# A change to a kernel

A Trainium2 kernel in Tile. Each change is traced through the code before it is run; then its result is given, and at the end why.

## The inputs

From the reference program:

~~~python
D_MODEL = 2048
BATCH = 1
SEQ = 512
DEPTH = 1
MIX_WIDTH = D_MODEL
CONV_WIDTH = D_MODEL // 2
CONV_K = 3
ATTN_WIDTH = MIX_WIDTH - CONV_WIDTH
DIFF_HEAD_DIM = 64
N_DIFF_HEADS = ATTN_WIDTH // (2 * DIFF_HEAD_DIM)
DIFF_V_DIM = 2 * DIFF_HEAD_DIM
Q_BLOCK = 128
ROPE_THETA = 10000.0
NORM_EPS = 1e-6
SUBLN_EPS = 1e-5
N_KEYS = 128
N_EXPERTS = N_KEYS * N_KEYS
PEER_HEADS = 8
PEER_KEY_DIM = 256
PEER_HALF = PEER_KEY_DIM // 2
PEER_TOPK = 16
PEER_BLOCK = 128
N_ADA = 6
IN_COLS = 3 * CONV_WIDTH + 3 * ATTN_WIDTH
kernel_name = "hymba_shortconv_diffattn_peer_adaln"
_drawn_inputs = setup_inputs
def setup_inputs(seed: int = 0) -> dict:
    key = jax.random.key(seed)
    ks = jax.random.split(key, 24)
    f32 = jnp.float32
    nrm = lambda k, shape, std: jax.random.normal(k, shape, f32) * std
    gain = lambda k, shape: 1.0 + 0.02 * jax.random.normal(k, shape, f32)
    L, D = DEPTH, D_MODEL
    return {
        "x": nrm(ks[0], (BATCH, SEQ, D), 1.0),
        "c": nrm(ks[1], (BATCH, D), 1.0),
        "positions": jnp.broadcast_to(jnp.arange(SEQ, dtype=jnp.int32), (BATCH, SEQ)),
        "w_ada": nrm(ks[2], (L, D, N_ADA * D), D ** -0.5),
        "b_ada": nrm(ks[3], (L, N_ADA * D), 0.02),
        "norm1_g": gain(ks[4], (L, D)),
        "w_in": nrm(ks[5], (L, D, IN_COLS), D ** -0.5),
        "conv_w": nrm(ks[6], (L, CONV_K, CONV_WIDTH), CONV_K ** -0.5),
        "q_norm_g": gain(ks[7], (L, DIFF_HEAD_DIM)),
        "k_norm_g": gain(ks[8], (L, DIFF_HEAD_DIM)),
        "lambda_q1": nrm(ks[9], (L, DIFF_HEAD_DIM), 0.1),
        "lambda_k1": nrm(ks[10], (L, DIFF_HEAD_DIM), 0.1),
        "lambda_q2": nrm(ks[11], (L, DIFF_HEAD_DIM), 0.1),
        "lambda_k2": nrm(ks[12], (L, DIFF_HEAD_DIM), 0.1),
        "subln_g": gain(ks[13], (L, DIFF_V_DIM)),
        "w_out": nrm(ks[14], (L, MIX_WIDTH, D), MIX_WIDTH ** -0.5),
        "norm2_g": gain(ks[15], (L, D)),
        "w_peer_q": nrm(ks[16], (L, D, PEER_HEADS * PEER_KEY_DIM), D ** -0.5),
        "sub_keys1": nrm(ks[17], (L, N_KEYS, PEER_HALF), PEER_HALF ** -0.5),
        "sub_keys2": nrm(ks[18], (L, N_KEYS, PEER_HALF), PEER_HALF ** -0.5),
        "expert_u": nrm(ks[19], (L, N_EXPERTS, D), D ** -0.5),
        "expert_v": nrm(ks[20], (L, N_EXPERTS, D), PEER_HEADS ** -0.5),
    }
def setup_inputs(seed=0):
    import zlib
    import numpy as np
    out = dict(_drawn_inputs(seed))
    spreads = {}
    factors = {'q_norm_g': 8.0,
     'k_norm_g': 8.0,
     'lambda_q1': 8.0,
     'lambda_k1': 8.0,
     'lambda_q2': 3.508,
     'lambda_k2': 6.457,
     'subln_g': 6.355,
     'norm2_g': 3.893}
    for name, (base, spread) in spreads.items():
        noise = np.random.default_rng([zlib.crc32(name.encode()), seed]).standard_normal(out[name].shape)
        drawn = base * np.exp(spread * noise) if base else spread * noise
        out[name] = __import__('jax').numpy.asarray(drawn.astype(out[name].dtype))
    for name, factor in factors.items():
        out[name] = (out[name] * factor).astype(out[name].dtype)
    return out
~~~

## The kernel

This version passes the check below. Parts that the changes do not touch are left out, as marked.

~~~python
import math
from contextlib import ExitStack
import numpy as np
import concourse.bass as bass
import concourse.tile as tile
from concourse import mybir
from concourse.masks import make_identity
F32 = mybir.dt.float32
F32R = mybir.dt.float32r
BF16 = mybir.dt.bfloat16
I32 = mybir.dt.int32
U32 = mybir.dt.uint32
AF = mybir.ActivationFunctionType
OP = mybir.AluOpType
AX = mybir.AxisListType
PSUM = bass.MemoryType.PSUM
P = 128
T = 512
D = 2048
KC = D // P
NT = T // P
NH = 8
NEXP = 16384
NK = 128
TOPK = 16
CONV = 1024
NORM_EPS = 1e-6
# ... lines 28 to 36 stand in the diff
def _two_pi_parts():
    rest, parts = 2.0 * math.pi, []
    for _ in range(3):
        e = math.floor(math.log2(rest)) - 7
        c = math.floor(rest / 2.0 ** e) * 2.0 ** e
        parts.append(c)
        rest -= c
    parts.append(float(np.float32(rest)))
# ... lines 45 to 59 stand in the diff
        return bass.AP(tensor=ap.tensor, offset=ap.offset, ap=[[0, P]] + list(ap.ap))
    with ExitStack() as ctx:
# ... lines 62 to 68 stand in the diff
        nc.vector.memset(ones, 1.0)
        eps1 = const.tile([P, 1], F32, name="eps1")
        nc.vector.memset(eps1, NORM_EPS)
        eps2 = const.tile([P, 1], F32, name="eps2")
        nc.vector.memset(eps2, SUBLN_EPS)
        modc = const.tile([P, 6, KC], F32, name="modc")
# ... lines 75 to 77 left out
        a_col = const.tile([P, 2, KC], F32, name="a_col")
        gsub = const.tile([P, 1], F32, name="gsub")
        keysT = const.tile([P, 2, P], F32, name="keysT")
        big_ctx = ctx.enter_context(ExitStack())
        big = big_ctx.enter_context(tc.tile_pool(name="big", bufs=1))
        def big_tile(i):
            return big.tile([P, 2, T], F32R, name=f"big{i}")
        pre = ctx.enter_context(ExitStack())
# ... lines 86 to 92 stand in the diff
        def pm():
            return psM.tile([P, T], F32, name="pm")
        with tc.tile_pool(name="vec", bufs=1) as vec:
# ... lines 96 to 114 left out
            nc.tensor.transpose(t_[:, 0:P], vrow, ident)
            nc.vector.tensor_copy(vcol, t_[:, 0:P])
            nc.vector.tensor_scalar(gsub, ccol[:, 40:41], 1.0 - LAM_INIT, None, op0=OP.mult)
            for i, kk in enumerate((sub_keys1, sub_keys2)):
                kr = vec.tile([P, P], F32, name=f"kr{i}")
                nc.sync.dma_start(kr, kk[0])
# ... lines 121 to 132 stand in the diff
                        nc.vector.tensor_scalar(acc, wt[:, k], s, None, op0=OP.mult)
                    else:
                        nc.vector.scalar_tensor_tensor(acc, wt[:, k], s, acc, op0=OP.mult, op1=OP.add)
            t = px()
            for j in range(4):
                nc.tensor.matmul(t[:, j:j + 1], acc[:, j * P:(j + 1) * P], ones[:, 0:1], start=True, stop=True)
            b0 = sec * KC + cq * 4
            nc.vector.tensor_tensor(out=modc[:, sec, cq * 4:cq * 4 + 4], in0=t[:, 0:4],
                                    in1=vcol[:, b0:b0 + 4], op=OP.add)
        def gain_col(n, sec, cq):
            s = slice(cq * 4, cq * 4 + 4)
# ... lines 144 to 150 stand in the diff
                a = xnp.tile([P, D], F32, name=f"xn{i}")
                nc.sync.dma_start(a, x[i * P:(i + 1) * P, :])
                sq = xt.tile([P, D], F32, name="sq", bufs=1)
                ss = xt.tile([P, 2], F32, name="ss")
# ... lines 155 to 184 stand in the diff
        qt = qkt.enter_context(tc.tile_pool(name="qt", bufs=2))
        qT = qk.tile([P, NH, T], F32, name="qT")
        kT = qk.tile([P, NH, T], F32, name="kT")
        vv = qk.tile([P, NT, CONV], F32, name="vv")
        tab = qk.tile([P, 4, NT, 64], F32, name="tab")
# ... lines 190 to 194 left out
        nc.gpsimd.iota(io, pattern=[[1, P]], base=0, channel_multiplier=-1, allow_small_or_imprecise_dtypes=True)
# ... lines 196 to 226 left out
        for i, l in enumerate((lambda_q1, lambda_q2, lambda_k1, lambda_k2)):
            nc.sync.dma_start(lm[:, i], on_all(l[0]))
        nc.vector.tensor_tensor(out=lm[:, 0:2], in0=lm[:, 0:2], in1=lm[:, 2:4], op=OP.mult)
        le = qt.tile([P, 2], F32, name="le", bufs=1)
        nc.vector.tensor_reduce(le, lm[:, 0:2], axis=AX.X, op=OP.add)
# ... lines 232 to 247 stand in the diff
                continue
            s, hg = divmod(g, 2)
            ss = qt.tile([P, NT, 8], F32, name="qss")
            raws = []
            for i in range(NT):
                r = qt.tile([P, 8, 64], F32, name=f"qraw{i}", bufs=1)
                nc.scalar.activation(r, banks[i].rearrange("p (h d) -> p h d", d=64), AF.Copy)
                sq = qt.tile([P, 8, 64], F32, name="qsq")
# ... lines 256 to 260 left out
            dst = (qT, kT)[s]
            for i in range(NT):
# ... lines 263 to 270 left out
                nc.vector.tensor_tensor(out=r, in0=r, in1=m, op=OP.add)
                t = px()
                rf = r.rearrange("p h d -> p (h d)")
                for h in range(4):
                    nc.tensor.transpose(t[:, h * P:(h + 1) * P], rf[:, h * P:(h + 1) * P], ident)
# ... lines 276 to 284 stand in the diff
            os_ = at.tile([P, 2, NT], F32, name="os_")
            for i in range(NT):
                w = (i + 1) * P
                pr, z = [], at.tile([P, 6], F32, name="z")
                for m in range(2):
                    sp = psS.tile([P, T], F32, name="sp")
# ... lines 291 to 296 left out
                    nc.scalar.activation(p_[:, :w], sp[:, :w], AF.Exp, bias=z[:, m:m + 1],
                                         accum_out=z[:, 2 + m:3 + m])
# ... lines 299 to 313 left out
                sq = at.tile([P, P], F32, name="osq")
                nc.scalar.activation(sq, osb[:, i], AF.Square, accum_out=os_[:, 0, i:i + 1])
            nc.scalar.activation(os_[:, 1], os_[:, 0], AF.Sqrt, bias=eps2, scale=1.0 / P)
            nc.vector.reciprocal(os_[:, 1], os_[:, 1])
            t = px()
            for i in range(NT):
                nc.vector.tensor_scalar(osb[:, i], osb[:, i], os_[:, 1, i:i + 1], None, op0=OP.mult)
# ... lines 321 to 327 stand in the diff
                banks = [pm() for _ in range(2)]
                for kq in range(4):
                    ws = weights(w_in, kq * 512, 4, g * CONV + cp * 256, 256)
                    for k in range(4):
                        kk = kq * 4 + k
                        for n2 in range(2):
                            for n, (a, b) in enumerate(PASSES):
                                nc.tensor.matmul(banks[n2], ws[:, a, k, n2 * P:(n2 + 1) * P], hT[kk][:, b],
                                                 start=(kk == 0 and n == 0), stop=(kk == KC - 1 and n == 2))
                for n2 in range(2):
                    if g == 1:
                        cc = at.tile([P, T], F32, name="cc")
                        nc.scalar.activation(cc, banks[n2], AF.Copy)
                        got.append(cc)
                        continue
                    chn = cp * 2 + n2
                    if g == 2:
                        z = at.tile([P, T + 2], F32, name="cz", bufs=1)
                        nc.vector.memset(z[:, 0:2], 0.0)
                        nc.vector.tensor_tensor(out=z[:, 2:], in0=banks[n2], in1=got[n2], op=OP.mult)
                        y = got[n2]
                        nc.vector.tensor_scalar(y, z[:, 0:T], ccol[:, 16 + chn:17 + chn], None, op0=OP.mult)
                        for j in (1, 2):
                            wc = ccol[:, 16 + j * 8 + chn:17 + j * 8 + chn]
                            nc.vector.scalar_tensor_tensor(y, z[:, j:T + j], wc, y, op0=OP.mult, op1=OP.add)
# ... lines 353 to 391 stand in the diff
                for i in range(NT):
                    nc.tensor.transpose(t[:, i * P:(i + 1) * P], xr[:, i, j * P:(j + 1) * P], ident)
# ... lines 394 to 406 stand in the diff
        rst = x1p.tile([P, T], F32, name="rst")
        nc.scalar.activation(rst, t, AF.Sqrt, bias=eps1, scale=1.0 / D)
# ... lines 409 to 415 stand in the diff
            nc.vector.scalar_tensor_tensor(xs, xs, a_col[:, 1, k:k + 1], rst, op0=OP.mult, op1=OP.mult)
            h2T[k] = big_tile(k)
            sh = modc[:, 3, k:k + 1]
            nc.scalar.activation(h2T[k][:, 0], xs, AF.Identity, bias=sh)
            nc.vector.scalar_tensor_tensor(h2T[k][:, 1], xs, sh, h2T[k][:, 0].bitcast(F32),
# ... lines 421 to 440 stand in the diff
            nc.vector.max_index(out=ix[:, 0:8], in_max=v[:, 0:8], in_values=s)
            nc.vector.max(out=v[:, 8:16], in_=tmp)
            nc.vector.max_index(out=ix[:, 8:16], in_max=v[:, 8:16], in_values=tmp)
        def select(i, hp, s):
            v = tk.tile([P, 2, 2, 16], F32, name="tkv")
# ... lines 446 to 454 left out
            ci = tk.tile([P, 2, NCAND], F32, name="ci")
# ... lines 456 to 464 left out
            for h in range(2):
                hh = hp * 2 + h
                px_ = tk.tile([P, 16], U32, name="tkp")
                pf = tk.tile([P, 16], F32, name="tkpf")
# ... lines 469 to 478 stand in the diff
                ws = weights(w_peer_q, kq * 256, 2, g * 512, 512)
                for k in range(2):
                    kk = kq * 2 + k
                    for j in range(4):
                        for n, (a, b) in enumerate(PASSES):
                            nc.tensor.matmul(banks[j], ws[:, a, k, j * P:(j + 1) * P], h2T[kk][:, b],
# ... lines 485 to 491 stand in the diff
                sp = psS.tile([P, T], F32, name="sp")
                for j in range(4):
                    nc.tensor.matmul(sp[:, j * P:(j + 1) * P], qs[j][:, i * P:(i + 1) * P], keysT[:, j % 2],
                                     start=True, stop=True)
# ... lines 496 to 503 stand in the diff
            nc.vector.tensor_copy(mx, gv[:, :, 0])
            nc.vector.tensor_tensor(out=gv, in0=gv, in1=mx[:, :, None].to_broadcast([P, 8, 16]), op=OP.subtract)
            nc.scalar.activation(gv, gv, AF.Exp)
# ... lines 507 to 533 stand in the diff
        psV = ctx.enter_context(tc.tile_pool(name="psV", bufs=4, space=PSUM))
        gp = ctx.enter_context(tc.tile_pool(name="gp", bufs=1))
# ... lines 536 to 631 stand in the diff
                nc.sync.dma_start(ur, expert_u[e * P:(e + 1) * P, hf * 1024:(hf + 1) * 1024])
                for q in range(2):
# ... lines 634 to 651 stand in the diff
                e0 = ch * CH + b2 * 2
                vr = vp.tile([P, 2, 512], F32, name="vr")
                nc.sync.dma_start(vr, expert_v[e0 * P:(e0 + 2) * P, dg * 512:(dg + 1) * 512]
                                  .rearrange("(b p) d -> p b d", p=P))
                vs = vp.tile([P, 2, 2, 512], F32R, name="vs")
                split(vs, vr)
                for bb in range(2):
                    b = b2 * 2 + bb
                    for j in range(4):
                        for n, (a, m) in enumerate(PASSES):
                            nc.tensor.matmul(pv[j][:, :TD], vs[:, a, bb, j * P:(j + 1) * P], W[e0 + bb][:, m],
                                             start=(b == 0 and n == 0), stop=(b == CH - 1 and n == 2))
            for j in range(4):
                k = dg * 4 + j
                if ch == 0:
# ... lines 667 to 710 stand in the diff
_OUTS = [((1, T, D), "float32")]
def kernel(**inputs):
# ... lines 713 to 716 left out
    for name in _INS:
        a = np.ascontiguousarray(inputs[name])
        arrays[f"in_{name}_dram"] = a
        args.append(nc.dram_tensor(f"in_{name}_dram", a.shape, mybir.dt.from_np(a.dtype), kind="ExternalInput").ap())
    for i, (shape, dtype) in enumerate(_OUTS):
        dt = mybir.dt.from_np(np.dtype(dtype))
        args.append(nc.dram_tensor(f"out_{i}_dram", shape, dt, kind="ExternalOutput").ap())
# ... lines 724 to 727 left out
~~~

## The check

Each version is built for the chip and then run in the instruction-level simulator with its race detector on. The run must end, and the outputs must be finite and agree with the reference within bounds. A version can fail by a data race, a semaphore race, a deadlock, NaN or inf, wrong values, a read of memory that it has not written, or a refusal by the build. The simulator fills memory that was never written with NaN and refuses most reads of bytes that still belong to an earlier tile. Tile gives a tile its slot at its first write; tiles of one tag take their slots in the order in which the code first writes them, while other ready work may be reordered; a deadlock over slots is found when the kernel is built. The race detector takes semaphore waits and drains, with what follows from them, as order. Queue order serves between TensorE's matmuls and transposes, except in the row-tile case below; on another engine it does not order a compute instruction's write after an earlier compute instruction's read, whatever the distance. It also counts as data races, when nothing orders them, two engines on one PSUM bank and 32-partition quadrant, reads included; two matmuls from different row tiles of one tiling mode into one bank and quadrant; and two Pool instructions in which different Q7 cores both read or both write the same 16 partitions, the cores being counted from each operand's start partition. A wait on an engine's compute instruction covers its earlier compute instructions. Most reads of SBUF or PSUM bytes last written under another tensor's name are refused, padding included.

## Change 1, to the kernel above

~~~diff
--- before.py
+++ after.py
@@ -28,9 +28,10 @@
 SUBLN_EPS = 1e-5
 THETA = 10000.0
 LAM_INIT = 0.8 - 0.6 * math.exp(0.0)
-TG = 192
+TG = 160
 TD = T - TG
 CH = 8
+GB = 32
 PASSES = ((0, 0), (0, 1), (1, 0))
 CAND = ((0, 2, 16), (2, 4, 8), (4, 8, 4), (8, 16, 1))
 NCAND = 72
@@ -45,15 +46,14 @@
     return parts
 def hymba_peer(tc, x, c, positions, w_ada, b_ada, norm1_g, w_in, conv_w, q_norm_g, k_norm_g,
                lambda_q1, lambda_k1, lambda_q2, lambda_k2, subln_g, w_out, norm2_g,
-               w_peer_q, sub_keys1, sub_keys2, expert_u, expert_v, out, dbg=None):
+               w_peer_q, sub_keys1, sub_keys2, expert_u, expert_v, out):
     nc = tc.nc
-    dbg = dbg or {}
     x, out = x[0], out[0]
     w_ada, w_in, w_out, w_peer_q = w_ada[0], w_in[0], w_out[0], w_peer_q[0]
     expert_u, expert_v = expert_u[0], expert_v[0]
-    def split(dst, src):
+    def split(dst, src, eng=None):
         nc.scalar.activation(dst[:, 0], src, AF.Copy)
-        nc.vector.tensor_tensor(out=dst[:, 1], in0=src, in1=dst[:, 0].bitcast(F32), op=OP.subtract)
+        (eng or nc.vector).tensor_tensor(out=dst[:, 1], in0=src, in1=dst[:, 0].bitcast(F32), op=OP.subtract)
     def rows(ap, n):
         return ap.rearrange("(r c) -> r c", r=n)
     def on_all(ap):
@@ -62,7 +62,9 @@
         const = ctx.enter_context(tc.tile_pool(name="const", bufs=1))
         y_dram = tc.dram_tile([KC, P, T], F32, name="y_dram")
         x1_dram = tc.dram_tile([KC, P, T], F32, name="x1_dram")
-        g_dram = tc.dram_tile([NK, NK, TD], F32, name="g_dram")
+        g_dram = tc.dram_tile([TD // GB, NK, NK, GB], F32, name="g_dram")
+        h_dram = tc.dram_tile([P, D], F32, name="h_dram")
+        a_dram = tc.dram_tile([P, D], F32, name="a_dram")
         ident = const.tile([P, P], F32, name="ident")
         make_identity(nc, ident)
         ones = const.tile([P, P], F32, name="ones")
@@ -86,7 +88,8 @@
         psX = pre.enter_context(tc.tile_pool(name="psX", bufs=2, space=PSUM))
         psM = pre.enter_context(tc.tile_pool(name="psM", bufs=4, space=PSUM))
         psS = pre.enter_context(tc.tile_pool(name="psS", bufs=2, space=PSUM))
-        gw = pre.enter_context(tc.tile_pool(name="gw", bufs=2))
+        gw_ctx = ctx.enter_context(ExitStack())
+        gw = gw_ctx.enter_context(tc.tile_pool(name="gw", bufs=2, side="right"))
         wp = pre.enter_context(tc.tile_pool(name="wp", bufs=2))
         def px():
             return psX.tile([P, T], F32, name="px")
@@ -121,12 +124,12 @@
                 t_ = px()
                 nc.tensor.transpose(t_[:, 0:P], kr, ident)
                 nc.vector.tensor_copy(keysT[:, i, :], t_[:, 0:P])
-        def ada(sec, cq, eng):
+        def ada(sec, cq):
             acc = gw.tile([P, 512], F32, name="ada_acc")
             c0 = sec * D + cq * 512
             for kq in range(8):
                 wt = gw.tile([P, 2, 512], F32, name="ada_w", bufs=3)
-                eng.dma_start(wt, w_ada[kq * 256:(kq + 1) * 256, c0:c0 + 512].rearrange("(k p) n -> p k n", p=P))
+                nc.sync.dma_start(wt, w_ada[kq * 256:(kq + 1) * 256, c0:c0 + 512].rearrange("(k p) n -> p k n", p=P))
                 for k in range(2):
                     s = scol[:, kq * 2 + k:kq * 2 + k + 1]
                     if kq == 0 and k == 0:
@@ -144,7 +147,22 @@
             nc.vector.scalar_tensor_tensor(a_col[:, n, s], modc[:, sec, s], 1.0,
                                            vcol[:, 96 + n * KC + cq * 4:96 + n * KC + cq * 4 + 4],
                                            op0=OP.add, op1=OP.mult)
+        def weights(w, r0, nk, c0, n):
+            raw = wp.tile([P, nk, n], F32, name="wraw", bufs=4)
+            nc.sync.dma_start(raw, w[r0:r0 + nk * P, c0:c0 + n].rearrange("(k p) n -> p k n", p=P))
+            ws = wp.tile([P, 2, nk, n], F32R, name="wsp", bufs=3)
+            split(ws, raw, nc.gpsimd)
+            return ws
         hT = [None] * KC
+        def qkv_mm(banks, g, kq):
+            ws = weights(w_in, kq * 256, 2, 3 * CONV + g * 512, 512)
+            for k in range(2):
+                kk = kq * 2 + k
+                for i in range(NT):
+                    for n, (a, b) in enumerate(PASSES):
+                        nc.tensor.matmul(banks[i], hT[kk][:, a, i * P:(i + 1) * P], ws[:, b, k],
+                                         start=(kk == 0 and n == 0), stop=(kk == KC - 1 and n == 2))
+        banks0 = [pm() for _ in range(NT)]
         with tc.tile_pool(name="xn", bufs=1) as xnp, tc.tile_pool(name="xt", bufs=2) as xt:
             xn = []
             for i in range(NT):
@@ -155,30 +173,22 @@
                 nc.scalar.activation(sq, a, AF.Square, accum_out=ss[:, 0:1])
                 nc.scalar.activation(ss[:, 1:2], ss[:, 0:1], AF.Sqrt, bias=eps1, scale=1.0 / D)
                 nc.vector.reciprocal(ss[:, 1:2], ss[:, 1:2])
-                nc.vector.tensor_scalar(a, a, ss[:, 1:2], None, op0=OP.mult)
+                nc.scalar.activation(a, a, AF.Copy, scale=ss[:, 1:2])
                 xn.append(a)
             for cq in range(4):
-                ada(0, cq, nc.sync)
-                ada(1, cq, nc.sync)
+                ada(0, cq)
+                ada(1, cq)
                 gain_col(0, 1, cq)
                 for k in range(cq * 4, cq * 4 + 4):
                     t = px()
                     for i in range(NT):
                         nc.tensor.transpose(t[:, i * P:(i + 1) * P], xn[i][:, k * P:(k + 1) * P], ident)
                     h = xt.tile([P, T], F32, name="h")
-                    nc.vector.tensor_scalar(h, t, a_col[:, 0, k:k + 1], modc[:, 0, k:k + 1],
-                                            op0=OP.mult, op1=OP.add)
+                    nc.scalar.activation(h, t, AF.Identity, scale=a_col[:, 0, k:k + 1], bias=modc[:, 0, k:k + 1])
                     hT[k] = big_tile(k)
-                    split(hT[k], h)
-        if "hT" in dbg:
-            for k in range(KC):
-                nc.sync.dma_start(dbg["hT"][k], hT[k].bitcast(F32))
-        def weights(w, r0, nk, c0, n, name="w"):
-            raw = wp.tile([P, nk, n], F32, name="wraw", bufs=4)
-            nc.sync.dma_start(raw, w[r0:r0 + nk * P, c0:c0 + n].rearrange("(k p) n -> p k n", p=P))
-            ws = wp.tile([P, 2, nk, n], F32R, name="wsp", bufs=3)
-            split(ws, raw)
-            return ws
+                    split(hT[k], h, nc.gpsimd)
+                qkv_mm(banks0, 0, 2 * cq)
+                qkv_mm(banks0, 0, 2 * cq + 1)
         att = pre.enter_context(ExitStack())
         qk = att.enter_context(tc.tile_pool(name="qk", bufs=1))
         qkt = att.enter_context(ExitStack())
@@ -232,16 +242,22 @@
         nc.scalar.activation(le, le, AF.Exp)
         nc.vector.tensor_tensor(out=nlam, in0=le[:, 1:2], in1=le[:, 0:1], op=OP.subtract)
         nc.vector.tensor_scalar(nlam, nlam, -LAM_INIT, None, op0=OP.add)
+        later = [(sec, cq) for sec in (2, 3, 4, 5) for cq in range(4)]
+        def ada_later(n):
+            for _ in range(n):
+                if later:
+                    sec, cq = later.pop(0)
+                    ada(sec, cq)
+                    if sec == 4:
+                        gain_col(1, 4, cq)
         for g in range(6):
-            banks = [pm() for _ in range(NT)]
-            for kq in range(8):
-                ws = weights(w_in, kq * 256, 2, 3 * CONV + g * 512, 512)
-                for k in range(2):
-                    kk = kq * 2 + k
-                    for i in range(NT):
-                        for n, (a, b) in enumerate(PASSES):
-                            nc.tensor.matmul(banks[i], hT[kk][:, a, i * P:(i + 1) * P], ws[:, b, k],
-                                             start=(kk == 0 and n == 0), stop=(kk == KC - 1 and n == 2))
+            if g == 0:
+                banks = banks0
+            else:
+                banks = [pm() for _ in range(NT)]
+                for kq in range(8):
+                    qkv_mm(banks, g, kq)
+                ada_later(2)
             if g >= 4:
                 for i in range(NT):
                     nc.scalar.activation(vv[:, i, (g - 4) * 512:(g - 3) * 512], banks[i], AF.Copy)
@@ -276,9 +292,6 @@
                 nc.scalar.activation(dst[:, hg * 4:hg * 4 + 4, i * P:(i + 1) * P],
                                      t.rearrange("p (h t) -> p h t", t=P), AF.Copy)
         qkt.close()
-        if "qT" in dbg:
-            nc.sync.dma_start(dbg["qT"], qT)
-            nc.sync.dma_start(dbg["kT"], kT)
         at = att.enter_context(tc.tile_pool(name="at", bufs=2))
         def head(h):
             osb = at.tile([P, NT, P], F32, name="osb")
@@ -321,7 +334,7 @@
                 nc.tensor.transpose(t[:, i * P:(i + 1) * P], osb[:, i], ident)
             yt = at.tile([P, T], F32, name="yt", bufs=1)
             nc.scalar.activation(yt, t, AF.Copy, scale=gsub)
-            nc.gpsimd.dma_start(y_dram[8 + h], yt)
+            nc.sync.dma_start(y_dram[8 + h], yt)
         def conv(cp):
             got = []
             for g in (1, 2, 0):
@@ -353,39 +366,39 @@
                     else:
                         y = got[n2]
                         nc.vector.tensor_tensor(out=y, in0=banks[n2], in1=y, op=OP.mult)
-                        nc.gpsimd.dma_start(y_dram[chn], y)
+                        nc.sync.dma_start(y_dram[chn], y)
         for cp in range(4):
-            conv(cp)
-            ada(2, cp, nc.gpsimd)
             head(2 * cp)
             head(2 * cp + 1)
+            conv(cp)
+            ada_later(2)
         att.close()
+        gw_ctx.close()
         wo = pre.enter_context(ExitStack())
         x1p = wo.enter_context(tc.tile_pool(name="x1p", bufs=1))
         xw = wo.enter_context(tc.tile_pool(name="xw", bufs=2))
         yT = [None] * KC
-        for k in range(KC):
+        order = list(range(6)) + list(range(8, KC)) + [6, 7]
+        for k in order:
             yr = xw.tile([P, T], F32, name="yr")
             nc.sync.dma_start(yr, y_dram[k])
             yT[k] = big_tile(k)
-            split(yT[k], yr)
+            split(yT[k], yr, nc.gpsimd)
         x1 = []
         sqs = x1p.tile([P, T], F32, name="sqs")
         for dg in range(4):
             xr = xw.tile([P, NT, 512], F32, name="xr")
-            nc.gpsimd.dma_start(xr, x[:, dg * 512:(dg + 1) * 512].rearrange("(i p) d -> p i d", p=P))
+            nc.sync.dma_start(xr, x[:, dg * 512:(dg + 1) * 512].rearrange("(i p) d -> p i d", p=P))
             banks = [pm() for _ in range(4)]
             for kq in range(8):
-                ws = weights(w_out, kq * 256, 2, dg * 512, 512)
+                kk0 = order[2 * kq]
+                ws = weights(w_out, kk0 * P, 2, dg * 512, 512)
                 for k in range(2):
-                    kk = kq * 2 + k
                     for j in range(4):
                         for n, (a, b) in enumerate(PASSES):
-                            nc.tensor.matmul(banks[j], ws[:, a, k, j * P:(j + 1) * P], yT[kk][:, b],
-                                             start=(kk == 0 and n == 0), stop=(kk == KC - 1 and n == 2))
-            ada(3, dg, nc.gpsimd)
-            ada(4, dg, nc.gpsimd)
-            gain_col(1, 4, dg)
+                            nc.tensor.matmul(banks[j], ws[:, a, k, j * P:(j + 1) * P], yT[kk0 + k][:, b],
+                                             start=(kq == 0 and k == 0 and n == 0),
+                                             stop=(kq == 7 and k == 1 and n == 2))
             for j in range(4):
                 k = dg * 4 + j
                 t = px()
@@ -394,13 +407,13 @@
                 xs = x1p.tile([P, T], F32, name=f"x1_{k}")
                 nc.scalar.activation(xs, t, AF.Copy)
                 nc.vector.scalar_tensor_tensor(xs, banks[j], modc[:, 2, k:k + 1], xs, op0=OP.mult, op1=OP.add)
-                nc.gpsimd.dma_start(x1_dram[k], xs)
+                nc.sync.dma_start(x1_dram[k], xs)
                 if k == 0:
                     nc.scalar.activation(sqs, xs, AF.Square)
                 else:
                     sq = xw.tile([P, T], F32, name="xsq")
                     nc.scalar.activation(sq, xs, AF.Square)
-                    nc.vector.tensor_tensor(out=sqs, in0=sqs, in1=sq, op=OP.add)
+                    nc.gpsimd.tensor_tensor(out=sqs, in0=sqs, in1=sq, op=OP.add)
                 x1.append(xs)
         t = px()
         nc.tensor.matmul(t, ones, sqs, start=True, stop=True)
@@ -409,7 +422,9 @@
         nc.vector.reciprocal(rst, rst)
         ga = ctx.enter_context(tc.tile_pool(name="ga", bufs=1, side="right"))
         NG = 2 if TG > P else 1
-        h2n = [ga.tile([P, D], F32, name=f"h2n{g}") for g in range(NG)]
+        nb = TG - P
+        fold = P // nb if nb else 0
+        h2n = ga.tile([P, D], F32, name="h2n")
         h2T = [None] * KC
         for k in range(KC):
             xs = x1[k]
@@ -421,20 +436,30 @@
                                            op0=OP.add, op1=OP.subtract)
             hg = xw.tile([P, 2 * P], F32, name="hg")
             nc.scalar.activation(hg[:, :TG], xs[:, :TG], AF.Identity, bias=sh)
-            if NG == 2:
-                nc.scalar.activation(hg[:, TG:], xs[:, P:TG], AF.Identity, bias=sh)
+            for f in range(1, fold):
+                nc.gpsimd.tensor_copy(hg[:, P + f * nb:P + (f + 1) * nb], hg[:, P:TG])
             t = px()
             for g in range(NG):
                 nc.tensor.transpose(t[:, g * P:(g + 1) * P], hg[:, g * P:(g + 1) * P], ident)
-            for g in range(NG):
-                nc.scalar.activation(h2n[g][:, k * P:(k + 1) * P], t[:, g * P:(g + 1) * P], AF.Copy)
+            nc.scalar.activation(h2n[:, k * P:(k + 1) * P], t[:, 0:P], AF.Copy)
+            if NG == 2:
+                hb = xw.tile([P, P], F32, name="hb")
+                nc.scalar.activation(hb, t[:, P:2 * P], AF.Copy)
+                nc.sync.dma_start(h_dram[:, k * P:(k + 1) * P], hb)
         wo.close()
+        res = ctx.enter_context(tc.tile_pool(name="res", bufs=1, side="right"))
+        hd_p = ctx.enter_context(tc.tile_pool(name="hd_p", bufs=1, side="right"))
         tk = pre.enter_context(tc.tile_pool(name="tk", bufs=2))
-        res = ctx.enter_context(tc.tile_pool(name="res", bufs=1, side="right"))
         iot = tk.tile([P, NCAND], F32, name="iot", bufs=1)
         nc.gpsimd.iota(iot, pattern=[[1, NCAND]], base=0, channel_multiplier=0, allow_small_or_imprecise_dtypes=True)
-        idxf = [res.tile([P, P], F32, name=f"idxf{i}") for i in range(NT)]
-        gate = [res.tile([P, P], F32, name=f"gate{i}") for i in range(NT)]
+        idxf = [tk.tile([P, P], F32, name=f"idxf{i}", bufs=1) for i in range(NT)]
+        gate = [(res if i == 0 else tk).tile([P, P], F32, name=f"gate{i}", bufs=1) for i in range(NT)]
+        hd = []
+        def dense_tokens(k):
+            t = hd_p.tile([P, 2, TD], F32R, name=f"hd{k}")
+            for a in range(2):
+                nc.scalar.activation(t[:, a], h2T[k][:, a, TG:].bitcast(F32), AF.Copy)
+            hd.append(t)
         def top16(v, ix, s, tmp):
             nc.vector.max(out=v[:, 0:8], in_=s)
             nc.vector.match_replace(out=tmp, in_to_replace=v[:, 0:8], in_values=s, imm_value=-3.0e38)
@@ -469,10 +494,11 @@
                 tmp = tk.tile([P, NCAND], F32, name="tkt2")
                 top16(gate[i][:, hh * 16:hh * 16 + 16], px_, cv[:, h], tmp)
                 nc.vector.tensor_copy(pf, px_)
-                for k in range(16):
-                    junk = tk.tile([P, NCAND], F32, name="tkj")
-                    nc.vector.scalar_tensor_tensor(junk, iot, pf[:, k:k + 1], ci[:, h], op0=OP.is_equal,
-                                                   op1=OP.mult, accum_out=idxf[i][:, hh * 16 + k:hh * 16 + k + 1])
+                eq = tk.tile([P, 16, NCAND], F32, name="tkj")
+                nc.vector.tensor_tensor(out=eq, in0=iot[:, None, :].to_broadcast([P, 16, NCAND]),
+                                        in1=pf[:, :, None].to_broadcast([P, 16, NCAND]), op=OP.is_equal)
+                nc.gpsimd.tensor_tensor(out=eq, in0=eq, in1=ci[:, h, None, :].to_broadcast([P, 16, NCAND]), op=OP.mult)
+                nc.vector.tensor_reduce(idxf[i][:, hh * 16:hh * 16 + 16], eq, axis=AX.X, op=OP.add)
         for g in range(4):
             banks = [pm() for _ in range(4)]
             for kq in range(8):
@@ -485,7 +511,7 @@
                                              start=(kk == 0 and n == 0), stop=(kk == KC - 1 and n == 2))
             qs = []
             for j in range(4):
-                q_ = tk.tile([P, T], F32, name=f"pq{j}")
+                q_ = tk.tile([P, T], F32, name=f"pq{j}", bufs=1)
                 nc.scalar.activation(q_, banks[j], AF.Copy)
                 qs.append(q_)
             for i in range(NT):
@@ -496,8 +522,14 @@
                 s = tk.tile([P, 2, 2, P], F32, name="tks")
                 nc.scalar.activation(s, sp.rearrange("p (h m n) -> p h m n", h=2, m=2), AF.Copy)
                 select(i, g, s)
-            ada(5, g, nc.gpsimd)
-        idxu, i1f, i2f = [None] * NT, [None] * NT, [None] * NT
+            for k in range(4 * g, 4 * g + 4):
+                dense_tokens(k)
+        idxu = [None] * NT
+        opT = [None] * NT
+        if NG == 2:
+            w = P // fold
+            ib = res.tile([P, w], U32, name="ib")
+            gb_ = res.tile([P, w], F32, name="gb_")
         for i in range(NT):
             gv = gate[i].rearrange("p (h k) -> p h k", k=16)
             mx = tk.tile([P, 8], F32, name="gmx")
@@ -507,27 +539,25 @@
             nc.vector.tensor_reduce(mx, gv, axis=AX.X, op=OP.add)
             nc.vector.reciprocal(mx, mx)
             nc.vector.tensor_tensor(out=gv, in0=gv, in1=mx[:, :, None].to_broadcast([P, 8, 16]), op=OP.mult)
-            idxu[i] = res.tile([P, P], U32, name=f"idxu{i}")
+            idxu[i] = (res if i == 0 else tk).tile([P, P], U32, name=f"idxu{i}", bufs=1)
             nc.vector.tensor_copy(idxu[i], idxf[i])
-            if "idx" in dbg:
-                nc.sync.dma_start(dbg["idx"][i], idxf[i])
-                nc.sync.dma_start(dbg["g"][i], gate[i])
-        if "x1" in dbg:
-            nc.sync.dma_start(dbg["x1"], x1_dram)
-            nc.sync.dma_start(dbg["y"], y_dram)
-            nc.sync.dma_start(dbg["modc"], modc)
-        if dbg.get("stop"):
-            pre.close()
-            return
+            if i == 1 and NG == 2:
+                for f in range(fold):
+                    nc.sync.dma_start(ib[f * nb:(f + 1) * nb, :], idxu[1][0:nb, f * w:(f + 1) * w])
+                    nc.sync.dma_start(gb_[f * nb:(f + 1) * nb, :], gate[1][0:nb, f * w:(f + 1) * w])
+            if (i + 1) * P > TG:
+                iu = tk.tile([P, 2, P], U32, name="iu")
+                fi = tk.tile([P, 2, P], F32, name="fi")
+                nc.vector.tensor_scalar(iu[:, 0], idxu[i], 7, None, op0=OP.logical_shift_right)
+                nc.vector.tensor_scalar(iu[:, 1], idxu[i], NK - 1, None, op0=OP.bitwise_and)
+                nc.vector.tensor_copy(fi, iu)
+                t = px()
+                nc.tensor.transpose(t[:, 0:P], fi[:, 0], ident)
+                nc.tensor.transpose(t[:, P:2 * P], fi[:, 1], ident)
+                nc.tensor.transpose(t[:, 2 * P:3 * P], gate[i], ident)
+                opT[i] = res.tile([P, 3, P], F32, name=f"opT{i}")
+                nc.scalar.activation(opT[i], t[:, 0:3 * P].rearrange("p (a t) -> p a t", t=P), AF.Copy)
         pre.close()
-        res2 = ctx.enter_context(tc.tile_pool(name="res2", bufs=1, side="right"))
-        hd_p = ctx.enter_context(tc.tile_pool(name="hd_p", bufs=1, side="right"))
-        hd = []
-        for k in range(KC):
-            t = hd_p.tile([P, 2, TD], F32R, name=f"hd{k}")
-            nc.scalar.activation(t[:, 0], h2T[k][:, 0, TG:].bitcast(F32), AF.Copy)
-            nc.vector.tensor_copy(t[:, 1], h2T[k][:, 1, TG:].bitcast(F32))
-            hd.append(t)
         big_ctx.close()
         psT = ctx.enter_context(tc.tile_pool(name="psT", bufs=2, space=PSUM))
         psA = ctx.enter_context(tc.tile_pool(name="psA", bufs=2, space=PSUM))
@@ -536,96 +566,48 @@
         wpool = ctx.enter_context(tc.tile_pool(name="wpool", bufs=CH + 2))
         up_ctx = ctx.enter_context(ExitStack())
         up = up_ctx.enter_context(tc.tile_pool(name="up", bufs=2))
-        slots = [(0, j) for j in range(P)]
         gidx, ggate = [idxu[0]], [gate[0]]
         if NG == 2:
-            nb = TG - P
-            fold = P // nb
-            w = P // fold
-            ib = gp.tile([P, w], U32, name="ib")
-            gb_ = gp.tile([P, w], F32, name="gb_")
-            for f in range(fold):
-                nc.sync.dma_start(ib[f * nb:(f + 1) * nb, :], idxu[1][0:nb, f * w:(f + 1) * w])
-                nc.sync.dma_start(gb_[f * nb:(f + 1) * nb, :], gate[1][0:nb, f * w:(f + 1) * w])
             gidx.append(ib)
             ggate.append(gb_)
-            slots += [(1, j) for j in range(w)]
-        ga_a = gp.tile([P, 2, P], F32, name="ga_a")
-        gacc = [gp.tile([P, D], F32, name=f"gacc{g}") for g in range(NG)]
-        def gather_u(n):
-            g, j = slots[n]
+        ga_a = gp.tile([P, P], F32, name="ga_a")
+        gacc = gp.tile([P, D], F32, name="gacc")
+        def gathered(src, g, j):
             t = gp.tile([P, D], F32, name="gt", bufs=2)
-            nc.gpsimd.indirect_dma_start(out=t, out_offset=None, in_=expert_u,
+            nc.gpsimd.indirect_dma_start(out=t, out_offset=None, in_=src,
                                          in_offset=bass.IndirectOffsetOnAxis(ap=gidx[g][:, j:j + 1], axis=0))
-            nc.vector.scalar_tensor_tensor(t, t, 1.0, h2n[g], op0=OP.mult, op1=OP.mult,
-                                           accum_out=ga_a[:, g, j:j + 1])
-        def gather_w():
-            for g in range(NG):
-                w = gidx[g].shape[1]
-                nc.scalar.activation(ga_a[:, g, :w], ga_a[:, g, :w], AF.Gelu)
-                nc.vector.tensor_tensor(out=ga_a[:, g, :w], in0=ga_a[:, g, :w], in1=ggate[g], op=OP.mult)
-        def gather_v(n):
-            g, j = slots[n]
-            t = gp.tile([P, D], F32, name="gt", bufs=2)
-            nc.gpsimd.indirect_dma_start(out=t, out_offset=None, in_=expert_v,
-                                         in_offset=bass.IndirectOffsetOnAxis(ap=gidx[g][:, j:j + 1], axis=0))
-            s = ga_a[:, g, j:j + 1]
+            return t
+        def gather_u(g, j):
+            t = gathered(expert_u, g, j)
+            nc.vector.scalar_tensor_tensor(t, t, 1.0, h2n, op0=OP.mult, op1=OP.mult, accum_out=ga_a[:, j:j + 1])
+        def gather_w(g, w):
+            nc.scalar.activation(ga_a[:, :w], ga_a[:, :w], AF.Gelu)
+            nc.vector.tensor_tensor(out=ga_a[:, :w], in0=ga_a[:, :w], in1=ggate[g], op=OP.mult)
+        def gather_v(g, j):
+            t = gathered(expert_v, g, j)
+            s = ga_a[:, j:j + 1]
             if j == 0:
-                nc.vector.tensor_scalar(gacc[g], t, s, None, op0=OP.mult)
+                nc.vector.tensor_scalar(gacc, t, s, None, op0=OP.mult)
             else:
-                nc.vector.scalar_tensor_tensor(gacc[g], t, s, gacc[g], op0=OP.mult, op1=OP.add)
-        steps = [(gather_u, n) for n in range(len(slots))] + [(gather_w, None)] + \
-                [(gather_v, n) for n in range(len(slots))]
+                nc.vector.scalar_tensor_tensor(gacc, t, s, gacc, op0=OP.mult, op1=OP.add)
+        def gather_next():
+            nc.sync.dma_start(a_dram, gacc)
+            nc.sync.dma_start(h2n, h_dram)
+        steps = []
+        for g in range(NG):
+            w = P if g == 0 else P // fold
+            if g:
+                steps.append((gather_next, ()))
+            steps += [(gather_u, (g, j)) for j in range(w)] + [(gather_w, (g, w))] + \
+                     [(gather_v, (g, j)) for j in range(w)]
         done = [0]
         def gather_to(frac):
-            upto = min(len(steps), math.ceil(len(steps) * frac))
-            while done[0] < upto:
-                f, n = steps[done[0]]
-                f() if n is None else f(n)
+            while done[0] < min(len(steps), math.ceil(len(steps) * frac)):
+                f, a = steps[done[0]]
+                f(*a)
                 done[0] += 1
-        NBLK = 64
-        with tc.tile_pool(name="gs", bufs=1) as gs:
-            iof = gs.tile([P, P], F32, name="iof")
-            nc.gpsimd.iota(iof, pattern=[[1, P]], base=0, channel_multiplier=0, allow_small_or_imprecise_dtypes=True)
-            opT = [None] * NT
-            for i in range(NT):
-                if (i + 1) * P <= TG:
-                    continue
-                iu = gs.tile([P, P], U32, name="iu", bufs=2)
-                fi = gs.tile([P, 2, P], F32, name="fi", bufs=2)
-                nc.vector.tensor_scalar(iu, idxu[i], 7, None, op0=OP.logical_shift_right)
-                nc.vector.tensor_copy(fi[:, 0], iu)
-                iu = gs.tile([P, P], U32, name="iu", bufs=2)
-                nc.vector.tensor_scalar(iu, idxu[i], NK - 1, None, op0=OP.bitwise_and)
-                nc.vector.tensor_copy(fi[:, 1], iu)
-                t = psT.tile([P, 4, P], F32, name="pt")
-                nc.tensor.transpose(t[:, 0], fi[:, 0], ident)
-                nc.tensor.transpose(t[:, 1], fi[:, 1], ident)
-                nc.tensor.transpose(t[:, 2], gate[i], ident)
-                o = gs.tile([P, 3, P], F32, name=f"opT{i}")
-                nc.scalar.activation(o, t[:, 0:3], AF.Copy)
-                opT[i] = o
-            for t0 in range(TG, T, NBLK):
-                gt_ = gs.tile([P, NK, NBLK], F32, name="gtile")
-                for t4 in range(0, NBLK, 4):
-                    pg = psV.tile([P, 4, P], F32, name="pv")
-                    for j in range(4):
-                        i, tt = divmod(t0 + t4 + j, P)
-                        o = opT[i]
-                        oh2 = gs.tile([P, P], F32, name="oh2", bufs=4)
-                        oh1 = gs.tile([P, P], F32, name="oh1", bufs=4)
-                        nc.vector.tensor_scalar(oh2, iof, o[:, 1, tt:tt + 1], None, op0=OP.is_equal)
-                        nc.vector.tensor_scalar(oh1, iof, o[:, 0, tt:tt + 1], o[:, 2, tt:tt + 1],
-                                                op0=OP.is_equal, op1=OP.mult)
-                        nc.tensor.matmul(pg[:, j], oh2, oh1, start=True, stop=True)
-                    nc.scalar.activation(gt_[:, :, t4:t4 + 4], pg.rearrange("p t n -> p n t"), AF.Copy)
-                nc.sync.dma_start(g_dram[:, :, t0 - TG:t0 - TG + NBLK], gt_)
-        vp = ctx.enter_context(tc.tile_pool(name="vp", bufs=2, side="right"))
-        acc = vp.tile([P, KC, TD], F32, name="acc", bufs=1)
-        W = {}
+        W, GE, G4 = {}, {}, {}
         def u_block(e):
-            g = up.tile([P, TD], F32, name="g", bufs=3)
-            nc.sync.dma_start(g, g_dram[:, e, :])
             pa = psA.tile([P, T], F32, name="pa")
             for hf in range(2):
                 ur = up.tile([P, 1024], F32, name="ur")
@@ -634,18 +616,46 @@
                     pt = psT.tile([P, 4, P], F32, name="pt")
                     for j in range(4):
                         nc.tensor.transpose(pt[:, j], ur[:, (q * 4 + j) * P:(q * 4 + j + 1) * P], ident)
-                    ut = up.tile([P, 2, 4, P], F32R, name="ut", bufs=5)
+                    ut = up.tile([P, 2, 4, P], F32R, name="ut", bufs=4)
                     split(ut, pt)
                     for j in range(4):
                         k = hf * 8 + q * 4 + j
                         for n, (a, b) in enumerate(PASSES):
                             nc.tensor.matmul(pa[:, :TD], ut[:, a, j], hd[k][:, b],
                                              start=(k == 0 and n == 0), stop=(k == KC - 1 and n == 2))
-            ge = up.tile([P, TD], F32, name="ge")
-            nc.scalar.activation(ge, pa[:, :TD], AF.Gelu)
-            nc.vector.tensor_tensor(out=ge, in0=ge, in1=g, op=OP.mult)
+            GE[e] = up.tile([P, TD // GB, GB], F32, name="ge", bufs=CH)
+            nc.scalar.activation(GE[e].rearrange("p b t -> p (b t)"), pa[:, :TD], AF.Gelu)
+        def w_block(e):
+            if e % 4 == 0:
+                G4[0] = up.tile([P, TD // GB, 4, GB], F32, name="g4")
+                nc.sync.dma_start(G4[0], g_dram[:, :, e:e + 4, :].rearrange("b p i t -> p b i t"))
+            ge = GE.pop(e)
+            nc.vector.tensor_tensor(out=ge, in0=ge, in1=G4[0][:, :, e % 4, :], op=OP.mult)
             W[e] = wpool.tile([P, 2, TD], F32R, name="W")
-            split(W[e], ge)
+            split(W[e], ge.rearrange("p b t -> p (b t)"))
+        with tc.tile_pool(name="gs", bufs=2) as gs:
+            iof = gs.tile([P, P], F32, name="iof", bufs=1)
+            nc.gpsimd.iota(iof, pattern=[[1, P]], base=0, channel_multiplier=0, allow_small_or_imprecise_dtypes=True)
+            for b in range(TD // GB):
+                gt_ = gs.tile([P, NK, GB], F32, name="gtile")
+                for t4 in range(0, GB, 4):
+                    i, tt = divmod(TG + b * GB + t4, P)
+                    o = opT[i]
+                    oh = gs.tile([P, 2, 4, P], F32, name="oh")
+                    nc.vector.tensor_tensor(out=oh, in0=iof[:, None, None, :].to_broadcast([P, 2, 4, P]),
+                                            in1=o[:, 0:2, tt:tt + 4, None].to_broadcast([P, 2, 4, P]), op=OP.is_equal)
+                    og = gs.tile([P, 4, P], F32, name="og")
+                    nc.gpsimd.tensor_tensor(out=og, in0=oh[:, 0], in1=o[:, 2, tt:tt + 4, None].to_broadcast([P, 4, P]),
+                                            op=OP.mult)
+                    pg = psV.tile([P, 4, P], F32, name="pv")
+                    for j in range(4):
+                        nc.tensor.matmul(pg[:, j], oh[:, 1, j], og[:, j], start=True, stop=True)
+                    nc.scalar.activation(gt_[:, :, t4:t4 + 4], pg.rearrange("p t n -> p n t"), AF.Copy)
+                nc.sync.dma_start(g_dram[b], gt_)
+                if b < CH:
+                    u_block(b)
+        vp = ctx.enter_context(tc.tile_pool(name="vp", bufs=2, side="right"))
+        acc = vp.tile([P, KC, TD], F32, name="acc", bufs=1)
         def v_group(ch, dg):
             pv = [psV.tile([P, T], F32, name="pv") for _ in range(4)]
             for b2 in range(CH // 2):
@@ -667,44 +677,52 @@
                     nc.vector.tensor_copy(acc[:, k], pv[j][:, :TD])
                 else:
                     nc.vector.tensor_tensor(out=acc[:, k], in0=acc[:, k], in1=pv[j][:, :TD], op=OP.add)
-        NB = NK
-        nch = NB // CH
+        nch = NK // CH
+        fin = None
         for ch in range(nch):
             for b in range(CH):
-                u_block(ch * CH + b)
-                gather_to((ch * CH + b + 1) / NB)
+                e = ch * CH + b
+                if ch:
+                    u_block(e)
+                w_block(e)
+                gather_to((e + 1) / NK)
             if ch == nch - 1:
                 up_ctx.close()
                 fin = ctx.enter_context(tc.tile_pool(name="fin", bufs=2))
             for dg in range(4):
                 v_group(ch, dg)
-                if ch == nch - 1:
-                    xs = fin.tile([P, 4, T], F32, name="xs", bufs=1)
-                    nc.sync.dma_start(xs, x1_dram[dg * 4:(dg + 1) * 4].rearrange("k p t -> p k t"))
+                if ch < nch - 1:
+                    continue
+                xs = fin.tile([P, 4, T], F32, name="xs", bufs=1)
+                nc.sync.dma_start(xs, x1_dram[dg * 4:(dg + 1) * 4].rearrange("k p t -> p k t"))
+                if NG == 2:
+                    ar = fin.tile([P, 512], F32, name="ar")
+                    nc.sync.dma_start(ar, a_dram[:, dg * 512:(dg + 1) * 512])
+                else:
+                    ar = gacc[:, dg * 512:(dg + 1) * 512]
+                for j in range(4):
+                    k = dg * 4 + j
+                    pt = psT.tile([P, 4, P], F32, name="pt")
+                    nc.tensor.transpose(pt[:, 0], ar[:, j * P:(j + 1) * P], ident)
+                    ft = fin.tile([P, TG], F32, name="ft")
+                    nc.scalar.activation(ft[:, 0:P], pt[:, 0], AF.Copy)
+                    if NG == 2:
+                        nc.tensor.transpose(pt[:, 1], gacc[:, k * P:(k + 1) * P], ident)
+                        nc.scalar.activation(ft[:, P:], pt[:, 1, 0:nb], AF.Copy)
+                        for f in range(1, fold):
+                            nc.vector.tensor_tensor(out=ft[:, P:], in0=ft[:, P:],
+                                                    in1=pt[:, 1, f * nb:(f + 1) * nb], op=OP.add)
+                    g2 = modc[:, 5, k:k + 1]
+                    nc.vector.scalar_tensor_tensor(xs[:, j, 0:TG], ft, g2, xs[:, j, 0:TG], op0=OP.mult, op1=OP.add)
+                    nc.vector.scalar_tensor_tensor(xs[:, j, TG:], acc[:, k], g2, xs[:, j, TG:],
+                                                   op0=OP.mult, op1=OP.add)
+                for i in range(NT):
+                    po = psV.tile([P, T], F32, name="pv")
                     for j in range(4):
-                        k = dg * 4 + j
-                        pt = psT.tile([P, 4, P], F32, name="pt")
-                        for g in range(NG):
-                            nc.tensor.transpose(pt[:, g], gacc[g][:, k * P:(k + 1) * P], ident)
-                        ft = fin.tile([P, TG], F32, name="ft")
-                        nc.scalar.activation(ft[:, 0:P], pt[:, 0], AF.Copy)
-                        if NG == 2:
-                            nc.scalar.activation(ft[:, P:], pt[:, 1, 0:nb], AF.Copy)
-                            for f in range(1, fold):
-                                nc.vector.tensor_tensor(out=ft[:, P:], in0=ft[:, P:],
-                                                        in1=pt[:, 1, f * nb:(f + 1) * nb], op=OP.add)
-                        g2 = modc[:, 5, k:k + 1]
-                        nc.vector.scalar_tensor_tensor(xs[:, j, 0:TG], ft, g2, xs[:, j, 0:TG],
-                                                       op0=OP.mult, op1=OP.add)
-                        nc.vector.scalar_tensor_tensor(xs[:, j, TG:], acc[:, k], g2, xs[:, j, TG:],
-                                                       op0=OP.mult, op1=OP.add)
-                    for i in range(NT):
-                        po = psV.tile([P, T], F32, name="pv")
-                        for j in range(4):
-                            nc.tensor.transpose(po[:, j * P:(j + 1) * P], xs[:, j, i * P:(i + 1) * P], ident)
-                        ot = fin.tile([P, T], F32, name="ot")
-                        nc.scalar.activation(ot, po, AF.Copy)
-                        nc.sync.dma_start(out[i * P:(i + 1) * P, dg * 512:(dg + 1) * 512], ot)
+                        nc.tensor.transpose(po[:, j * P:(j + 1) * P], xs[:, j, i * P:(i + 1) * P], ident)
+                    ot = fin.tile([P, T], F32, name="ot")
+                    nc.scalar.activation(ot, po, AF.Copy)
+                    nc.sync.dma_start(out[i * P:(i + 1) * P, dg * 512:(dg + 1) * 512], ot)
 _INS = ["x", "c", "positions", "w_ada", "b_ada", "norm1_g", "w_in", "conv_w", "q_norm_g", "k_norm_g",
         "lambda_q1", "lambda_k1", "lambda_q2", "lambda_k2", "subln_g", "w_out", "norm2_g",
         "w_peer_q", "sub_keys1", "sub_keys2", "expert_u", "expert_v"]
~~~

### Trace

1. The diff, hunk by hunk.
- Constants: TG 192→160, so TD = 352; GB = 32.
- `split` takes an engine; `dbg` goes.
- `g_dram` becomes [11,128,128,32]; `h_dram` and `a_dram` are new.
- `gw` moves to the right side; `ada` always loads on sync.
- `weights` and `qkv_mm` move up; `banks0` takes four psM banks during the xn phase.
- Scaling moves to ScalarE, low halves to Pool.
- `ada_later` spreads sections 2 to 5; heads run before conv; `gw_ctx.close()`.
- The yT load and w_out follow `order`; `sqs` adds on Pool.
- One `h2n`; folded `hg`, `hb`→`h_dram`.
- tk/res/hd_p: `idxf`, `gate`, `idxu`, `opT`, `dense_tokens`; `eq` replaces the 16-step loop.
- Gather: one `gacc`, one `ga_a`, `gather_next`.
- `u_block`/`w_block` split, `GE`, `G4`, batched one-hots, new final section.

2. Does `ada_later` produce every `modc` column before its use? `later` has 16 entries. g = 1..5 pops 10: section 2 cq 0..3, section 3 cq 0..3, section 4 cq 0..1. The four cp trips ask for 8 and take the last 6. The list is empty before `gw_ctx.close()`, and `gain_col(1, 4, cq)` runs for all four cq. `modc[:, 2..5]` and `a_col[:, 1]` are thus written before the output projection. Closed.

3. Can `banks0` starve something? psM has 4 slots, all taken; the xn phase and `ada` use `px()` only. `qkv_mm(banks0, 0, 2*cq)` and `2*cq+1` read hT 4cq..4cq+3, just produced. Trip cq=0 uses kk 0..3 with start at kk=0; cq=3 reaches kk=15 with stop. Each tile is [128,512] F32, a whole bank, so transposes into psX clear no bits there. g=0 evacuates `banks0` before g=1 calls `pm()`. No cycle.

4. Pool operands. `split(..., nc.gpsimd)` is called for `raw`, `h` and `yr`, all SBUF; `split(ut, pt)` reads PSUM and keeps VectorE. `sqs`, `hg`, `eq` and `og` are SBUF too. Every Pool operand starts at partition 0, so core k stays on its own 16 partitions. The Trainium skill page on the GPSIMD engine bars only PSUM here. Float32r as Pool's output dtype is new; VectorE writes the same dtype in the same form, and no printed line shows a refusal. A small doubt stays.

5. `order` is 0..5, 8..15, 6, 7. `order[2*kq]` gives 0,2,4,8,10,12,14,6; each `kk0+1` is its neighbour, so two contiguous weight blocks match `yT[kk0 + k]`. Start falls at kq=0,k=0 and stop at kq=7,k=1. All 16 are covered.

6. Is `hg` fully written? nb = 32, fold = 4. ScalarE writes columns 0..159; Pool writes 160..191, 192..223, 224..255 from 128..159. The second transpose reads 128..255, all written. Its rows are four copies of tokens 128..159. `hb` fills all 16 column blocks of `h_dram` before `gather_next` reads it. `ib[f*32:(f+1)*32]` takes experts f*32..f*32+31 of those tokens, width 32, so rows and copies agree.

7. Group change in the gather. `gather_next` stores `gacc` to `a_dram`, then loads `h2n`. Group 1's j=0 `gather_v` overwrites `gacc` after that read, and group 1's first `gather_u` reads the new `h2n`; Tile tracks both tiles and DRAM tiles. `ga_a[:, :32]` is rewritten after group 0's last read. Steps are 257 + 1 + 65 = 323; at e=127 the fraction is 1, so all run. The final section sums columns f*32 of `pt[:, 1]` for f=0..3 into 32 token columns, and `ar` supplies group 0. Correct values.

8. Do tiles outlive their pool? `pre.close()` ends tk. `gate[0]`, `idxu[0]`, `ib`, `gb_`, `opT[1..3]` are in res, and `hd` in hd_p is written before `big_ctx.close()`. `gate[1]` is copied before the close. Nothing later names a tk tile.

9. `eq`: [128,16,72], one match per row k, multiplied by `ci` and summed; one nonzero plus zeros is exact below 16384. This equals the old accum loop. Operands have two free dimensions.

10. G layout. TD/GB = 11 exactly. b=0: token 160 gives i=1, tt=32; b=10, t4=28: token 508, i=3, tt=124. Four-token groups never cross 128. The in1 of `oh` is [2,4,128] with steps 128,1,0: three free dimensions beside the partition. The matmul gives rows = low index, columns = high index times gate. `g_dram[b, low, high, t]` is read as `[:, :, e:e+4, :]` to p,b,i,t; `G4[0][:, :, e % 4, :]` is the high index e, with b,t in token order, matching `GE`. All 11 stores precede the first load through the DRAM tile's tracking.

11. Slots. GE has 8: u_block 0..7 fills them inside the gs loop, w_block 0..7 frees them before u_block 8. W has 10: eight for a chunk, then v_group releases them before the third tile of the next chunk is needed. G4 has 2. PSUM is psT 2 + psA 2 + psV 4 = 8 banks. Could a tag's order force a circle? u_block does not depend on `g_dram`, so no.

12. Space, late phase, in bytes. gp 25088, wpool 28160, up 8192+16384+11264+11264 = 47104, h2n 8192, res 5888, hd_p 45056: 159488. Const, with its unprinted columns taken at up to 512 each, is about 3776: 163264. gs adds 512+32768+8192+4096 = 45568, giving 208832. vp instead adds 8192+16384+22528 = 47104, giving 210368. The limit of 208 KiB is 212992, as the Trainium skill's SBUF page has it approximately. It fits by about 2.6 KB.

13. Space, tk phase. const, big 65536 and wp 40960 make 110272; right 59136; tk's printed tiles with a modest allowance for the omitted lines about 36800. Total about 206200, under the limit with 6 to 7 KB left. The xn phase is about 172 KB. The hidden tk lines prevent an exact sum.

14. Stack order. Right: gw closes before ga, then res, hd_p, vp. Left: tk closes with pre, then big, then gp, wpool, up, gs, then fin after up. Each side closes from its top.

15. PSUM in the final section: `pt[:, 0]` is read by ScalarE before the transpose into `pt[:, 1]`; both share a bank, and Tile serialises same-bank accesses of two engines within one tile. VectorE takes one PSUM input per add.

16. Weighing: no wrong index, unwritten byte or slot circle was found. The riskiest new access is the `G4` load from the regrouped `g_dram`, closed by `g_dram[b], gt_` covering b = 0..10. What remains is a possible refusal by the build, over space or over a Pool operand. A pass is forecast.

Verdict before the run: it passes the check (chance of passing: 79 in 100).

### Result

The version passed the check.

## Why change 1 passed

A near version was refused by the build:

~~~text
ValueError: Not enough space for pool "tk" with 43.90625 kb per partition, max_allocated=0 in MemoryType.SB. There was 26.75 kb per partition left
  Pool allocated at kernel.py:450
  line 741, in kernel: hymba_peer(tc, *args)
  line 61, in hymba_peer: with ExitStack() as ctx:
~~~

From that version to this one:

~~~diff
--- before.py
+++ after.py
@@ -89,5 +89,6 @@
         psM = pre.enter_context(tc.tile_pool(name="psM", bufs=4, space=PSUM))
         psS = pre.enter_context(tc.tile_pool(name="psS", bufs=2, space=PSUM))
-        gw = pre.enter_context(tc.tile_pool(name="gw", bufs=2))
+        gw_ctx = ctx.enter_context(ExitStack())
+        gw = gw_ctx.enter_context(tc.tile_pool(name="gw", bufs=2, side="right"))
         wp = pre.enter_context(tc.tile_pool(name="wp", bufs=2))
         def px():
@@ -373,4 +374,5 @@
             ada_later(2)
         att.close()
+        gw_ctx.close()
         wo = pre.enter_context(ExitStack())
         x1p = wo.enter_context(tc.tile_pool(name="x1p", bufs=1))
@@ -510,5 +512,5 @@
             qs = []
             for j in range(4):
-                q_ = tk.tile([P, T], F32, name=f"pq{j}")
+                q_ = tk.tile([P, T], F32, name=f"pq{j}", bufs=1)
                 nc.scalar.activation(q_, banks[j], AF.Copy)
                 qs.append(q_)
~~~

The tight place is SBUF space when `tk` is allocated. That space is the builder's own rule, stated in its message: the pool must fit in the KB per partition that are left.

The near version asked for 43.90625 KB with 26.75 KB left, and two edits close the gap.

First, `gw` held `ada_acc` (2 × 2048 bytes) and `ada_w` (3 × 4096 bytes), 16 KB in all. In `pre` it lived until `pre.close()`, so it was still held beside `tk`. Now `side="right"` and `gw_ctx.close()` end it before `ga`, `res` and `hd_p` open on that side. This leaves 42.75 KB.

Second, `name=f"pq{j}", bufs=1` halves four tags of 2048-byte tiles. It saves 8 KB and brings `tk` to 35.90625 KB.

The margin is then 6.84375 KB. By this count neither edit suffices alone: 43.90625 exceeds 42.75, and 35.90625 exceeds 26.75 (each alone not run).

The early close is safe because `later` is empty by then. Its 16 entries are popped ten times in the QKV loop, and the last six go in the head and conv loop.

One `pq` slot per tag costs overlap, not correctness, since Tile orders each rewrite after the previous `g`'s matmul reads.

On a chip. No chip run of this version is shown, and a pass in the simulator leaves that open.

The trace in hindsight. Step 13 decided it. It estimated `tk` at about 36800 bytes and 6 to 7 KB left; the message gives 36768 bytes and 6.84375 KB after the edits. That step rested on an allowance for left-out `tk` lines, and step 12 on a guessed `const`. Step 2 closed the early end of `gw` by counting `later`. The result settles the doubts of steps 4 and 16: the build accepted Pool writing float32r and had room for every pool, including the late phase that step 12 put about 2.6 KB under the limit.

To carry over. When a change adds or enlarges a pool, sum every pool still open at that allocation, including ones kept alive only by an outer stack, and check that the last use of any pool closed early precedes its close.
